# A change to a kernel

A Trainium2 kernel in raw Bass. Each change is traced through the code before it is run; then its result is given, and at the end why.

## The inputs

From the reference program:

~~~python
D_MODEL = 1024
BATCH = 1
SEQ = 512
DEPTH = 2
DEC_BATCH = 1
DEC_SEQ = 512
PAST_LEN = 128
HEAD_DIM = 128
N_MEM = 256
MEM_HEADS = 4
MEM_WIDTH = MEM_HEADS * HEAD_DIM
DIL_GROUPS = ((128, 1), (512, 4), (2048, 16))
DIL_HEADS = 8
DIL_WIDTH = DIL_HEADS * HEAD_DIM
GLA_HEADS = 4
GLA_DK = D_MODEL // 2 // GLA_HEADS
GLA_DV = D_MODEL // GLA_HEADS
GLA_KW = GLA_HEADS * GLA_DK
GLA_VW = GLA_HEADS * GLA_DV
GLA_RANK = 16
GLA_TAU = 16.0
GLA_CHUNK = 64
BRANCH_A = DIL_WIDTH + MEM_WIDTH
BRANCH_B = GLA_VW + MEM_WIDTH
IN_A = 3 * len(DIL_GROUPS) * DIL_WIDTH + MEM_WIDTH + BRANCH_A
IN_B = 2 * GLA_KW + GLA_VW + 2 * GLA_RANK + MEM_WIDTH + BRANCH_B
N_A = (DEPTH + 1) // 2
N_B = DEPTH // 2
EPS = 1e-6
NEG = -1e30
kernel_name = 'hybrid_dilated_gla_memory_encoder'
F32 = jnp.float32
_drawn_inputs = setup_inputs
def setup_inputs(seed: int = 0) -> dict:
    key = jax.random.key(seed)
    ks = jax.random.split(key, 24)
    def w(k, shape, fan_in):
        return jax.random.normal(k, shape, F32) * (fan_in ** -0.5)
    def gain(k, shape):
        return 1.0 + 0.02 * jax.random.normal(k, shape, F32)
    return {
        'x_prompt': jax.random.normal(ks[0], (BATCH, SEQ, D_MODEL), F32),
        'x_sample': jax.random.normal(ks[1], (DEC_BATCH, DEC_SEQ, D_MODEL), F32),
        'mem_prompt': jax.random.normal(ks[2], (BATCH, N_MEM, D_MODEL), F32),
        'mem_sample': jax.random.normal(ks[3], (DEC_BATCH, N_MEM, D_MODEL), F32),
        'a_ln': gain(ks[4], (N_A, D_MODEL)),
        'a_win': w(ks[5], (N_A, D_MODEL, IN_A), D_MODEL),
        'a_mln': gain(ks[6], (N_A, D_MODEL)),
        'a_wmem': w(ks[7], (N_A, D_MODEL, 2 * MEM_WIDTH), D_MODEL),
        'a_wout': w(ks[8], (N_A, BRANCH_A, D_MODEL), BRANCH_A),
        'b_ln': gain(ks[9], (N_B, D_MODEL)),
        'b_win': w(ks[10], (N_B, D_MODEL, IN_B), D_MODEL),
        'b_wg_f': w(ks[11], (N_B, GLA_RANK, GLA_KW), GLA_RANK),
        'b_bg_f': 0.1 * jax.random.normal(ks[12], (N_B, GLA_KW), F32),
        'b_wg_b': w(ks[13], (N_B, GLA_RANK, GLA_KW), GLA_RANK),
        'b_bg_b': 0.1 * jax.random.normal(ks[14], (N_B, GLA_KW), F32),
        'b_onorm': gain(ks[15], (N_B, GLA_DV)),
        'b_mln': gain(ks[16], (N_B, D_MODEL)),
        'b_wmem': w(ks[17], (N_B, D_MODEL, 2 * MEM_WIDTH), D_MODEL),
        'b_wout': w(ks[18], (N_B, BRANCH_B, D_MODEL), BRANCH_B),
        'lnf': gain(ks[19], (D_MODEL,)),
    }
def setup_inputs(seed=0):
    import zlib
    import numpy as np
    out = dict(_drawn_inputs(seed))
    spreads = {}
    factors = {'a_ln': 8.0,
     'a_mln': 8.0,
     'b_ln': 3.149,
     'b_bg_f': 4.2,
     'b_bg_b': 11.96,
     'b_onorm': 55.752,
     'b_mln': 23.995,
     'lnf': 8.049}
    for name, (base, spread) in spreads.items():
        noise = np.random.default_rng([zlib.crc32(name.encode()), seed]).standard_normal(out[name].shape)
        drawn = base * np.exp(spread * noise) if base else spread * noise
        out[name] = __import__('jax').numpy.asarray(drawn.astype(out[name].dtype))
    for name, factor in factors.items():
        out[name] = (out[name] * factor).astype(out[name].dtype)
    return out
~~~

## The kernel

This version passes the check below. Parts that the changes do not touch are left out, as marked.

~~~python
from contextlib import ExitStack
import numpy as np
import concourse.bass as bass
from concourse import mybir
F32 = mybir.dt.float32
F32R = mybir.dt.float32r
U32 = mybir.dt.uint32
ALU = mybir.AluOpType
ACT = mybir.ActivationFunctionType
AX = mybir.AxisListType.X
P = 128
D = 1024
KC = D // P
SEQ = 512
NS = 2
TOK = NS * SEQ
NT = TOK // P
# ... lines 18 to 20 left out
DIL_HEADS = 8
DIL_W = DIL_HEADS * HD
NG = 3
MEM_HEADS = 4
MEM_W = MEM_HEADS * HD
RES = 4
# ... lines 27 to 29 left out
FC = BRANCH // P
GLA_HEADS = 4
GDV = 256
GDK = 128
RANK = 16
# ... lines 35 to 43 left out
PAIRS_HEAD = 5
# ... lines 45 to 48 left out
C_MEM = [0]
C_OUT = [0]
C_LR = C_OUT[0] + KC
C_GLA = C_LR + 1
# ... lines 53 to 58 stand in the diff
def halves(j0, per, h, c):
    return (per // 2) * h + (j0 + c) // 2
def root_start(act, out, var, var_done, root, m):
# ... lines 62 to 64 left out
    act.activation(out, out, ACT.Exp, scale=-0.5).then_inc(root, 1)
# ... lines 66 to 74 left out
def build(nc, A):
    with ExitStack() as top:
        def sb(name, shape, dt=F32, stack=top):
            return stack.enter_context(nc.sbuf_tensor(name, shape, dt))
        def sem(name):
            return top.enter_context(nc.semaphore(name))
# ... lines 81 to 85 left out
        y_scratch = [scratch(f"y_scratch{i}", (FC, P, TOK)) for i in range(2)]
        def ps(name, n):
            return top.enter_context(nc.psum_tensor(name, [P, n], F32))
        z_ps = [ps("z_ps0", 512), ps("z_ps1", 512)]
        s_ps = ps("s_ps", 1024)
# ... lines 91 to 93 left out
        ident = sb("ident", [P, P])
# ... lines 95 to 99 left out
        w_hi = [sb(f"w_hi{i}", [P, FC, P], F32R) for i in range(2)]
        w_lo = [sb(f"w_lo{i}", [P, FC, P], F32R) for i in range(2)]
        ring_in = [sem("ring_in0"), sem("ring_in1")]
        hi_done, lo_done = sem("hi_done"), sem("lo_done")
        z_ready = [sem("z_ready0"), sem("z_ready1")]
        z_free = [sem("z_free0"), sem("z_free1")]
        sum_done, var_done, root, step = (sem("norm_" + n) for n in ("sum_done", "var_done", "root", "step"))
        h_done, hh_done, hl_pool, hl_dve, diag_done, row_done = (
            sem("norm_" + n) for n in ("h_done", "hh_done", "hl_pool", "hl_dve", "diag_done", "row_done"))
# ... lines 109 to 122 left out
        def w_load(sp, w, col, slot, j, nk=KC):
            columns = w_view(w, col)
            need(sp, lo_done, j - 1)
            sp.dma_start(w_raw[slot][:, 0:nk, :], columns).then_inc(ring_in[slot], 16)
        def split_hi(act, j, j_half, slot, nk=KC):
            act.wait_ge(ring_in[slot], 16 * j_half + 16)
            need(act, z_ready[1], j - 1)
            act.activation(w_hi[slot][:, 0:nk, :], w_raw[slot][:, 0:nk, :], ACT.Copy).then_inc(hi_done, 1)
        def split_lo(dve, j, slot, nk=KC):
# ... lines 132 to 141 stand in the diff
            for k in range(nk):
                if arrival is not None:
                    pe.wait_ge(arrival, k + 1)
                pe.matmul(z_ps[s][:, 0:width], w_hi[slot][:, k, :], hi[k][:, tok], start=(k == 0), stop=False)
                pe.matmul(z_ps[s][:, 0:width], w_hi[slot][:, k, :], lo[k][:, tok], start=False, stop=False)
# ... lines 147 to 155 left out
        raw = {"A11": w_raw[0][:, 0:4, :], "A12": w_raw[0][:, 4:8, :], "A21": w_raw[1][:, 0:4, :],
               "A22": w_raw[1][:, 4:8, :], "X": w_raw[0][:, 8:12, :], "Y": w_raw[1][:, 8:12, :]}
        op_raw = [raw[n] for n in ("A11", "X", "A22", "A21", "A11", "A12", "Y")]
        strassen_sems = [nc.alloc_semaphore("dil_" + n) for n in (
            "a22_in", "a21_in", "a11_in", "a12_in", "y22_in", "s_sum", "hi_op", "lo_op", "prod", "z_act", "z_dve")]
# ... lines 161 to 203 left out
        def product(pe, h_hi, h_lo, j, p, i, u, arrival=None):
# ... lines 205 to 231 left out
        eps_col, half_col = sb("eps_col", [P, 1]), sb("half_col", [P, 1])
# ... lines 233 to 239 stand in the diff
            M0 = 3
            TS = NT // NS
            rows = (o_ps, v_ps)
            toks = [slice(s * SEQ, (s + 1) * SEQ) for s in range(NS)]
# ... lines 244 to 249 stand in the diff
                if on_dve(n):
# ... lines 251 to 259 left out
            def act_part(act, square):
                def start(s):
                    root_start(act, rstd[:, tiles[s]], var[:, tiles[s]], var_done, root, M0 + s)
                def high(n):
# ... lines 264 to 282 stand in the diff
                def squares(s):
                    pe.wait_ge(acc_whole, s + 1)
                    for t in range(TS):
                        at = (s * TS + t) * P
                        mm = pe.matmul(sums[s][:, t:t + 1], acc[0][:, at:at + P], ones[:, 0:1], start=True, stop=True)
                    mm.then_inc(sum_done, 1)
                def spread(s):
                    for t in range(TS):
                        pe.wait_ge(diag_done, s * TS + t + 1)
                        pe.matmul(rows[s][:, t * P:(t + 1) * P], ones[:], diag[:, s * TS + t, :], start=True, stop=True)\
# ... lines 293 to 317 stand in the diff
                def whole(s):
                    squares_ready(s)
                    dve.tensor_tensor(acc[0][:, toks[s]], acc[0][:, toks[s]], acc[1][:, toks[s]], ALU.add).then_inc(acc_whole, 1)
                def variance(s):
                    dve.wait_ge(sum_done, s + 1)
                    dve.tensor_scalar(var[:, tiles[s]], sums[s], 1.0 / D, EPS, ALU.mult, ALU.add).then_inc(var_done, 1)
# ... lines 324 to 332 stand in the diff
                        low_part_done(dve, n - NB)
                    if k == 0:
                        dve.wait_ge(row_done, (s + 1) * TS)
                    dve.scalar_tensor_tensor(out=h[n % NB][:], in0=xT[:, k, toks[s]], scalar=gains[:, gain, k:k + 1],
                                             in1=rows[s][:], op0=ALU.mult, op1=ALU.mult).then_inc(h_done, 1)
                def low(n):
                    low_part(dve, n).then_inc(hl_dve, 1)
                split_lo(dve, first_chunk, slot)
                add(0)
# ... lines 342 to 362 stand in the diff
                    if n - 2 >= KC and on_dve(n - 2):
                        low(n - 2)
# ... lines 365 to 369 left out
        def prologue(xa, qkv, h_hi, h_lo, early, st):
            NR, NM = 8, MT // P
            N = NT + NM
            rows, mg, wk = [a[:] for a in early[:NR]], early[NR:NR + 2], [a[:] for a in early[NR + 2:]]
            mt = qkv[:, 4:8, :].rearrange("p a (b i) -> p (a b) i", b=2)
            sums, rstd, var, tmp = (sb(f"an_{n}", [P, N], stack=st) for n in ("sums", "rstd", "var", "tmp"))
# ... lines 376 to 456 left out
                def spread(s):
                    for t in range(4):
                        pe.wait_ge(diag_done, NM + 4 * s + t + 1)
                        pe.matmul(banks[s][:, t * P:(t + 1) * P], ones[:], diag[:, 4 * (1 - s) + t, :], start=True, stop=True)\
                            .then_inc(row_done, 1)
# ... lines 462 to 531 left out
                def high(o):
                    for b in range(2):
                        operand_ready(act, o, b)
                        if o in (3, 4):
                            act.wait_ge(turned, N)
                        if o in (5, 6):
                            act.wait_ge(kv_done, MEM_HEADS)
                        act.activation(h_hi[:, o, 2 * b:2 * b + 2, :], place[o][:, 2 * b:2 * b + 2, :], ACT.Copy).then_inc(hh_done, 1)
# ... lines 540 to 591 left out
                def variance(g):
                    dve.wait_ge(sq_done, 4 * g + 4)
                    dve.tensor_scalar(var[:, GROUPS[g]], sums[:, GROUPS[g]], 1.0 / D, EPS, ALU.mult, ALU.add).then_inc(var_done, 1)
# ... lines 595 to 708 left out
        def evict_act(act, qkv, j, p, i, natural, func=ACT.Copy):
# ... lines 710 to 721 left out
        def dilated(qkv, work, h_hi, h_lo, y_stored, ended):
# ... lines 723 to 1080 left out
            return dil_sems
        def memory_a(qkv, work, mix_stored, mix_count, y_stored, ended):
            with ExitStack() as st:
                m_g, kT = memory_views(work)[:2]
                xT = sb("xb", [P, KC, TOK], stack=st)
# ... lines 1086 to 1091 stand in the diff
                mx, nm, l, rl = (sb("a" + n, [P, 2, 2], stack=st) for n in ("mxm", "nmm", "lm", "rlm"))
                (v_done, qk_done, max_done, neg_done, exp_done, rl_done, p_ready, tr_done,
# ... lines 1094 to 1100 stand in the diff
                    nc.clear_and_free_semaphores(ended)
                @block.sync
                def _(sp):
# ... lines 1104 to 1109 stand in the diff
                        if h < 2:
# ... lines 1111 to 1120 stand in the diff
                    def scores(h, p_):
                        N = NP * h + p_
                        s, b = p_ // 2, p_ % 2 * 512
                        need(pe, exp_done, 2 * N - 2)
                        for t in range(2):
                            tok = s * SEQ + (2 * (p_ % 2) + t) * P
# ... lines 1127 to 1129 left out
                    def values(h, m):
                        if m == 0:
                            pe.wait_ge(wv_in[h % 2], 16 * (h // 2) + 16)
                            need(pe, v_ready, h - 1)
                        for k in range(KC):
                            mm = pe.matmul(z_ps[h % 2][:, m * HD:(m + 1) * HD], m_g[:, k, m * P:(m + 1) * P],
                                           w_raw[h % 2][:, k, :], start=(k == 0), stop=(k == KC - 1))
                        if m == MT // P - 1:
                            mm.then_inc(v_done, 1)
                    def turn_probs(h, p_):
                        N = NP * h + p_
# ... lines 1141 to 1154 left out
                    def rest(h, n):
                        if n == 0:
                            turn_probs(h, 2)
                            weighted_values(h, 0)
                        if n == 1:
                            turn_probs(h, 3)
                        if n == 2:
                            weighted_values(h, 1)
                    def turn_x(b):
                        if b == 0:
                            pe.wait_ge(x_in, 32)
                        if b == 1:
                            pe.wait_ge(v_ready, MEM_HEADS - 1)
                        need(pe, x_moved[b % 2], b // 2)
                        for k in range(4):
                            at = (4 * (b % 2) + k) * P
                            tr = pe.transpose((v_ps, z_ps[0])[b % 2][:, k * P:(k + 1) * P], x_rows[:, b // 2, at:at + P], ident[:])
                        tr.then_inc(x_turned, 1)
                    for h in range(MEM_HEADS):
                        for n in range(4):
                            scores(h, n)
                            values(h, n)
                            if h > 0:
# ... lines 1178 to 1194 stand in the diff
                        N = NP * h + p_
# ... lines 1196 to 1198 left out
                        for t in range(2):
                            act.activation(p[b][:, t, :], s_ps[:, b * 512 + t * NMEM:b * 512 + (t + 1) * NMEM], ACT.Exp,
                                           bias=nm[:, b, t:t + 1], scale=SCALE, accum_out=l[:, b, t:t + 1])\
                                .then_inc(exp_done, 1)
                    def move_probs(h, p_):
                        N = NP * h + p_
# ... lines 1205 to 1207 left out
                            need(act, pv_done, NS * h)
# ... lines 1209 to 1214 stand in the diff
                            need(act, pv_done, NS * h)
                            act.activation(v[:], z_ps[h % 2][:].rearrange("p (t e) -> p t e", e=HD), ACT.Copy).then_inc(v_ready, 1)
# ... lines 1217 to 1222 left out
                    for h in range(MEM_HEADS):
                        for n in range(4):
                            if h > 0:
                                rest(h - 1, n)
# ... lines 1227 to 1232 stand in the diff
                            .then_inc(x_moved[1], 1)
                    rest(MEM_HEADS - 1, 0)
                    move_x(1)
# ... lines 1236 to 1245 stand in the diff
                    def softmax_in(h, p_):
                        N = NP * h + p_
# ... lines 1248 to 1253 left out
                    def softmax_out(h, p_):
                        N = NP * h + p_
# ... lines 1256 to 1262 left out
                    def finish(h, s):
# ... lines 1264 to 1266 left out
                        tok = slice(s * SEQ, (s + 1) * SEQ)
                        dve.tensor_tensor(y[:, tok], o_ps[:], qkv[:, 2 * h + 1, tok], ALU.mult).then_inc(y_done, 1)
                    def rest(h, n):
                        if n == 1:
# ... lines 1271 to 1282 stand in the diff
                            .then_inc(x_moved[0], 1)
                    move_x(0)
                    move_x(2)
                    move_x(4)
                    rest(MEM_HEADS - 1, 1)
# ... lines 1288 to 1297 stand in the diff
        def memory_b(qm, gm, m_g, wkv, parts, mix_stored, y_stored):
            with ExitStack() as st:
# ... lines 1300 to 1303 left out
                y_raw = [sb(f"bm_raw{b}", [P, TOK], stack=st) for b in range(2)]
# ... lines 1305 to 1320 left out
                    def fetch(f):
                        sp.wait_ge(mix_stored, 32 * (f // 2) + 32)
                        need(sp, yl, f - 1)
                        sp.dma_start(y_raw[f % 2][:], y_scratch[1][f]).then_inc(y_in[f % 2], 16)
# ... lines 1325 to 1334 left out
                def _(pe):
                    def keys(h, part):
# ... lines 1337 to 1345 stand in the diff
                        s, b = p_ // 2, p_ % 2 * 512
                        if p_ == 0:
                            pe.wait_ge(k_moved, h + 1)
                        need(pe, exp_done, 2 * N - 2)
                        for t in range(2):
                            tok = s * SEQ + (2 * (p_ % 2) + t) * P
# ... lines 1352 to 1354 left out
                    def values(h, m):
                        if m == 0:
                            need(pe, v_ready, h - 1)
                        for k in range(KC):
                            mm = pe.matmul(z_ps[h % 2][:, m * HD:(m + 1) * HD], m_g[:, k, m * P:(m + 1) * P],
                                           wkv[h % 2][:, 1, k, :], start=(k == 0), stop=(k == KC - 1))
                        if m == MT // P - 1:
                            mm.then_inc(v_done, 1)
                    def turn_probs(h, p_):
                        N = NP * h + p_
# ... lines 1365 to 1378 left out
                    def rest(h, n):
                        if n == 0:
                            turn_probs(h, 2)
                            weighted_values(h, 0)
                        if n == 1:
# ... lines 1384 to 1403 stand in the diff
                        N = NP * h + p_
# ... lines 1405 to 1411 left out
                    def move_probs(h, p_):
                        N = NP * h + p_
# ... lines 1414 to 1420 left out
                    def high(f):
                        act.wait_ge(y_in[f % 2], 16 * (f // 2) + 16)
                        act.activation(parts[:, f, :], y_raw[f % 2][:], ACT.Copy).then_inc(yh, 1)
# ... lines 1424 to 1449 left out
                def _(dve):
                    def move_keys(h):
                        dve.wait_ge(k_done, h + 1)
                        dve.tensor_copy(kT[:, h, :], v_ps[:]).then_inc(k_moved, 1)
                    def softmax_in(h, p_):
                        N = NP * h + p_
# ... lines 1456 to 1461 left out
                    def softmax_out(h, p_):
                        N = NP * h + p_
# ... lines 1464 to 1470 left out
                    def finish(h, s):
# ... lines 1472 to 1474 left out
                        tok = slice(s * SEQ, (s + 1) * SEQ)
                        dve.tensor_tensor(y[:, tok], o_ps[:], gm[h][:, tok], ALU.mult).then_inc(y_done, 1)
                    def low(f):
                        dve.wait_ge(yh, f + 1)
                        dve.tensor_tensor(parts[:, NY + f, :], y_raw[f % 2][:], parts[:, f, :].bitcast(F32), ALU.subtract)\
                            .then_inc(yl, 1)
                    def rest(h, n):
                        if n == 1:
                            finish(h, 0)
                        if n == 3:
                            finish(h, 1)
                    move_keys(0)
# ... lines 1487 to 1492 stand in the diff
                            if h == 0 and n == 0:
# ... lines 1494 to 1511 stand in the diff
            res_in2 = sem(f"{tag}out_res_in2")
            sq_done, acc_done = sem(f"{tag}out_sq_done"), sem(f"{tag}out_acc_done")
            w = A[tag + "_wout"][0]
            C0 = C_OUT[i]
            last_stage = i == 1
            PAIRS = KC // 2
            TAIL = FC - 2
# ... lines 1519 to 1524 stand in the diff
                    g = f - ready
                    need(sp, yl, g + 1 - NB)
# ... lines 1527 to 1574 left out
            def _(pe):
# ... lines 1576 to 1578 left out
                def step(b, f):
                    pe.wait_ge(lo_done, C0 + b + 1)
                    need(pe, yl, f - ready + 1)
                    for s in range(NS):
                        out, tok = first_banks[b][s], slice(s * SEQ, (s + 1) * SEQ)
                        pe.matmul(out, w_hi[(C0 + b) % 2][:, f, :], y_hi[f][:, tok], start=(f == 0), stop=False)
                        pe.matmul(out, w_hi[(C0 + b) % 2][:, f, :], y_lo[f][:, tok], start=False, stop=False)
                        mm = pe.matmul(out, w_lo[(C0 + b) % 2][:, f, :], y_hi[f][:, tok], start=False, stop=(f == FC - 1))
                        if f == FC - 1:
                            mm.then_inc(z_ready[s], 1)
                for s in range(NS):
# ... lines 1590 to 1596 stand in the diff
                with pe.Fori(1, PAIRS - 1) as d2:
                    pair(d2)
                c, slot = C0 + KC - 1, (C0 + KC - 1) % 2
# ... lines 1600 to 1602 left out
                def last(f):
                    if f == 0:
                        pe.wait_ge(z_free[1], c)
                    tok = slice(SEQ, TOK)
# ... lines 1607 to 1696 left out
        with ExitStack() as layer:
            qkv = sb("qkv", [P, 8, TOK], stack=layer)
            y_stored = dil_stored
            work = sb("work", [P, KC * TOK], stack=layer)
            with ExitStack() as st:
# ... lines 1702 to 1708 left out
                h_hi, h_lo = (sb(n, [P, OPS, 4, SEQ], F32R, stack=st) for n in ("ah_hi", "ah_lo"))
# ... lines 1710 to 1716 stand in the diff
            with ExitStack() as inner:
                sb("xb_home", [P, KC, TOK], stack=inner)
# ... lines 1719 to 1726 stand in the diff
                qm, gm, m_g, wkv = gla(hi, lo, gate, y_stored, keep)
                memory_b(qm, gm, m_g, wkv, h_parts, y_stored, mem_stored[1])
            xb = sb("xc", [P, KC, TOK], stack=layer)
# ... lines 1730 to 1738 stand in the diff
    rows = [sb(f"f_rows{i}", [P, D], stack=st) for i in range(NR)]
    turned, moved0, moved1 = (sem("f_" + n) for n in ("turned", "moved0", "moved1"))
    moved = (moved0, moved1)
    stored = [sem(f"f_stored{i}") for i in range(NR)]
    M0, W0 = 5, NS
    TS = NT // NS
    tiles = [slice(s * TS, (s + 1) * TS) for s in range(NS)]
    toks = [slice(s * SEQ, (s + 1) * SEQ) for s in range(NS)]
# ... lines 1747 to 1808 left out
        def variance(s):
            dve.wait_ge(sum_done, W0 + s + 1)
            dve.tensor_scalar(var[:, tiles[s]], sum_ps[s][:, 0:TS], 1.0 / D, EPS, ALU.mult, ALU.add).then_inc(var_done, 1)
# ... lines 1812 to 1834 left out
def make_gla(nc, A, env):
    sb, sem, unit, w_load = env["sb"], env["sem"], env["unit"], env["w_load"]
    split_hi, split_lo, silu_pair = env["split_hi"], env["split_lo"], env["silu_pair"]
    z_ps, s_ps, t_ps, o_ps, v_ps = env["z_ps"], env["s_ps"], env["t_ps"], env["o_ps"], env["v_ps"]
    z_ready, z_free, ident, ones = env["z_ready"], env["z_free"], env["ident"], env["ones"]
    carrier, gains, load_key_value = env["carrier"], env["gains"], env["load_key_value"]
    mt_scratch, m_row_scratch = env["mt_scratch"], env["m_row_scratch"]
    w_raw, onorm, eps_col, y_scratch = env["w_raw"], env["onorm"], env["eps_col"], env["y_scratch"]
# ... lines 1843 to 1851 left out
    def stage(hi, lo, gate, y_stored, keep):
        with ExitStack() as st:
# ... lines 1854 to 1874 left out
            lrT = sb("g_lrT", [2 * RANK, TOK], stack=st)
# ... lines 1876 to 1898 left out
            def toks(s):
                return slice(s * SEQ, (s + 1) * SEQ)
            def chunk(h, c):
                return C_GLA + GLA_C * h + c
            def slot_of(c):
                return (C_GLA + c) % 2
# ... lines 1905 to 1935 left out
            def _(pool):
# ... lines 1937 to 1952 left out
                def rest(h, n):
                    if n == 4:
                        squares(h, 0)
                    if n == 5:
                        squares(h, 1)
# ... lines 1958 to 1971 left out
                for n in range(8):
                    rest(GLA_HEADS - 1, n)
                pool.wait_ge(wg_in, 32 * (GLA_HEADS + 1))
            @block.tensor
            def _(pe):
                def gates(h):
                    pe.wait_ge(wg_in, 32 * h + 32)
                    need(pe, kd_ready, 2 * h)
                    for d, dst in enumerate((s_ps, t_ps)):
                        for s in range(NS):
                            mm = pe.matmul(dst[:, toks(s)], wg[:, d, :], lrT[:, toks(s)], start=True, stop=True)
                        mm.then_inc(x_done, 1)
                def level(h, i):
                    dst = (s_ps, t_ps)[i % 2]
                    if i == 0:
                        for s in range(NS):
                            pe.wait_ge(z_free[s], chunk(h, K) + 1)
# ... lines 1989 to 2070 left out
                def head(h, before):
                    for n in range(SLOTS):
                        c = n // 2
# ... lines 2074 to 2080 stand in the diff
                            gates(h)
# ... lines 2082 to 2098 left out
            def _(act):
# ... lines 2100 to 2128 left out
                def move_keys(h):
                    act.wait_ge(lev_done, NLD * (h + 1))
                    for d, src in enumerate((s_ps, t_ps)):
                        act.activation(kd[:, d, :, :], src[:].rearrange("p (t e) -> p t e", e=P), ACT.Copy)\
                            .then_inc(kd_ready, 1)
# ... lines 2134 to 2144 left out
                def rest(h, n):
                    if n == 1:
                        move_keys(h)
                    if n in (4, 5):
                        move_outputs(h, n - 4)
                    if n in (6, 7):
                        root(h, n - 6)
# ... lines 2152 to 2169 left out
                def head(h, before):
                    for n in range(SLOTS):
# ... lines 2172 to 2185 left out
                        if n == 9:
                            query_exps(h)
# ... lines 2188 to 2194 stand in the diff
                act.preload_act_table_set("natural_log_exp_and_others")
# ... lines 2196 to 2436 left out
~~~

## The check

Each version is built for the chip and then run in the instruction-level simulator with its race detector on. The run must end, and the outputs must be finite and agree with the reference within bounds. A version can fail by a data race, a semaphore race, a deadlock, NaN or inf, wrong values, a read of memory that it has not written, or a refusal by the build. The simulator fills memory that was never written with NaN and refuses most reads of bytes that still belong to an earlier tile. The race detector takes semaphore waits and drains, with what follows from them, as order. Queue order serves between TensorE's matmuls and transposes, except in the row-tile case below; on another engine it does not order a compute instruction's write after an earlier compute instruction's read, whatever the distance. It also counts as data races, when nothing orders them, two engines on one PSUM bank and 32-partition quadrant, reads included; two matmuls from different row tiles of one tiling mode into one bank and quadrant; and two Pool instructions in which different Q7 cores both read or both write the same 16 partitions, the cores being counted from each operand's start partition. A wait on an engine's compute instruction covers its earlier compute instructions. Most reads of SBUF or PSUM bytes last written under another tensor's name are refused, padding included.

## Change 1, to the kernel above

~~~diff
--- before.py
+++ after.py
@@ -53,6 +53,8 @@
 C_MEM.append(C_GLA + GLA_HEADS * GLA_C)
 C_OUT.append(C_MEM[1] + 2 * MEM_HEADS)
 C_END = C_OUT[1] + KC
+AHEAD = 4
+EARLY = 6
 def need(engine, semaphore, count):
     if not isinstance(count, int) or count > 0:
         engine.wait_ge(semaphore, count)
@@ -132,10 +134,10 @@
             dve.wait_ge(hi_done, j + 1)
             dve.tensor_tensor(w_lo[slot][:, 0:nk, :], w_raw[slot][:, 0:nk, :],
                               w_hi[slot][:, 0:nk, :].bitcast(F32), ALU.subtract).then_inc(lo_done, 1)
-        def unit(pe, j, slot, s, hi, lo, width=SEQ, nk=KC, arrival=None):
+        def unit(pe, j, slot, s, hi, lo, width=SEQ, nk=KC, arrival=None, free=None):
             if s == 0:
                 pe.wait_ge(lo_done, j + 1)
-            need(pe, z_free[s], j)
+            need(pe, z_free[s], j if free is None else free)
             tok = slice(s * width, (s + 1) * width)
             if not isinstance(hi, list):
                 hi, lo = [hi[:, k, :] for k in range(nk)], [lo[:, k, :] for k in range(nk)]
@@ -233,7 +235,7 @@
         cell = [sb("cell0", [P, 1]), sb("cell1", [P, 1])]
         eps_set = sem("eps_set")
         def norm_b(xT, acc, gain, hi, lo, first_chunk, st):
-            NB, N = 4, NS * KC
+            NB, N = 8, NS * KC
             rstd, var, tmp = (sb(f"bn_{n}", [P, NT], stack=st) for n in ("rstd", "var", "tmp"))
             diag = sb("bn_diag", [P, NT, P], stack=st)
             h = [sb(f"bn_h{i}", [P, SEQ], stack=st) for i in range(NB)]
@@ -244,6 +246,7 @@
             sums = [t_ps[:, s * SEQ:s * SEQ + TS] for s in range(NS)]
             tiles = [slice(s * TS, (s + 1) * TS) for s in range(NS)]
             slot = first_chunk % 2
+            ranks = [s_ps[:, t] for t in toks]
             def on_dve(n):
                 return n % 4 == 3
             def low_part_done(eng, n):
@@ -264,19 +267,24 @@
                     s, k = n // KC, n % KC
                     act.wait_ge(h_done, n + 1)
                     act.activation(hi[:, k, toks[s]], h[n % NB][:], ACT.Copy).then_inc(hh_done, 1)
+                def diagonals(s):
+                    act.wait_ge(step, 4 * (M0 + s + 1))
+                    for t in range(s * TS, (s + 1) * TS):
+                        act.activation(diag[:, t, :], ident[:], ACT.Copy, scale=rstd[:, t:t + 1]).then_inc(diag_done, 1)
                 split_hi(act, first_chunk, first_chunk // 2, slot)
                 square(0)
                 start(0)
-                high(0)
-                high(1)
+                diagonals(0)
+                for n in range(4):
+                    high(n)
                 square(1)
-                high(2)
-                high(3)
                 high(4)
+                split_hi(act, first_chunk + 1, (first_chunk + 1) // 2, 1 - slot)
+                high(5)
                 start(1)
-                for n in range(5, KC):
-                    high(n)
-                split_hi(act, first_chunk + 1, (first_chunk + 1) // 2, (first_chunk + 1) % 2)
+                high(6)
+                high(7)
+                diagonals(1)
                 for n in range(KC, N):
                     high(n)
             def pe_part(pe, last):
@@ -293,25 +301,33 @@
                             .then_inc(row_done, 1)
                 def low_rank(s, k):
                     low_part_done(pe, s * KC + k)
-                    pe.matmul(z_ps[s][:], w_hi[slot][:, k, :], hi[:, k, toks[s]], start=(k == 0), stop=False)
-                    pe.matmul(z_ps[s][:], w_hi[slot][:, k, :], lo[:, k, toks[s]], start=False, stop=False)
-                    mm = pe.matmul(z_ps[s][:], w_lo[slot][:, k, :], hi[:, k, toks[s]], start=False, stop=(k == KC - 1))
+                    pe.matmul(ranks[s], w_hi[slot][:, k, :], hi[:, k, toks[s]], start=(k == 0), stop=False)
+                    pe.matmul(ranks[s], w_hi[slot][:, k, :], lo[:, k, toks[s]], start=False, stop=False)
+                    mm = pe.matmul(ranks[s], w_lo[slot][:, k, :], hi[:, k, toks[s]], start=False, stop=(k == KC - 1))
                     if k == KC - 1:
                         mm.then_inc(z_ready[s], 1)
+                def queries():
+                    pe.wait_ge(lo_done, first_chunk + 2)
+                    pe.wait_ge(z_free[0], first_chunk)
+                    for k in range(KC):
+                        pe.matmul(z_ps[0][:], w_hi[1 - slot][:, k, :], hi[:, k, toks[0]], start=(k == 0), stop=False)
+                        pe.matmul(z_ps[0][:], w_hi[1 - slot][:, k, :], lo[:, k, toks[0]], start=False, stop=False)
+                        mm = pe.matmul(z_ps[0][:], w_lo[1 - slot][:, k, :], hi[:, k, toks[0]], start=False, stop=(k == KC - 1))
+                    mm.then_inc(z_ready[0], 1)
                 for f in range(FC):
                     last(f)
-                    if f == 4:
+                    if f == 3:
                         squares(0)
-                    if f == FC - 2:
+                    if f == 7:
                         spread(0)
                 pe.wait_ge(lo_done, first_chunk + 1)
-                pe.wait_ge(z_free[0], first_chunk)
                 for k in range(KC):
                     low_rank(0, k)
-                    if k == 1:
+                    if k == 2:
                         squares(1)
-                spread(1)
-                pe.wait_ge(z_free[1], first_chunk)
+                    if k == KC - 2:
+                        spread(1)
+                queries()
                 for k in range(KC):
                     low_rank(1, k)
             def dve_part(dve, add, squares_ready):
@@ -324,9 +340,6 @@
                 def refine(s):
                     c = tiles[s]
                     root_refine(dve, rstd[:, c], var[:, c], tmp[:, c], root, step, M0 + s)
-                    dve.wait_ge(step, 4 * (M0 + s + 1))
-                    for t in range(s * TS, (s + 1) * TS):
-                        dve.tensor_scalar(diag[:, t, :], ident[:], rstd[:, t:t + 1], None, ALU.mult).then_inc(diag_done, 1)
                 def piece(n):
                     s, k = n // KC, n % KC
                     if n >= NB:
@@ -342,21 +355,19 @@
                 whole(0)
                 variance(0)
                 refine(0)
-                piece(0)
-                piece(1)
+                for n in range(4):
+                    piece(n)
                 add(1)
-                piece(2)
+                piece(4)
                 whole(1)
-                piece(3)
-                piece(4)
-                variance(1)
                 low(3)
                 piece(5)
+                piece(6)
+                variance(1)
+                piece(7)
                 refine(1)
-                piece(6)
-                piece(7)
                 low(7)
-                split_lo(dve, first_chunk + 1, (first_chunk + 1) % 2)
+                split_lo(dve, first_chunk + 1, 1 - slot)
                 for n in range(KC, N + 2):
                     if n < N:
                         piece(n)
@@ -1086,6 +1097,7 @@
                 x_rows = sb("ax_rows", [P, NT, D], stack=st)
                 x_in, x_turned, x_moved0, x_moved1 = (sem("amem_" + n) for n in ("x_in", "x_turned", "x_moved0", "x_moved1"))
                 x_moved = (x_moved0, x_moved1)
+                y_first = sb("am_raw", [P, TOK], stack=st)
                 v = sb("avm", [P, MT // P, HD], stack=st)
                 p = [sb(f"apm{b}", [P, 2, NMEM], stack=st) for b in range(2)]
                 pT = [sb(f"apmT{s}", [P, 2, SEQ], stack=st) for s in range(NS)]
@@ -1094,7 +1106,10 @@
                  pt_ready, v_ready, pv_done, y_done) = (sem("amem_" + n) for n in (
                      "v_done", "qk_done", "max_done", "neg_done", "exp_done", "rl_done",
                      "p_ready", "tr_done", "pt_ready", "v_ready", "pv_done", "y_done"))
+                parts = sb("ay_b", [P, 2 * AHEAD, TOK], F32R, stack=st)
+                y_in, yh, yl = (sem("amem_" + n) for n in ("y_in", "yh", "yl"))
                 NP = 4
+                CHUNK_AT, WEIGHTS_AT = {2: 0, 5: 1, 9: 2, 12: 3}, 13
                 block = st.enter_context(nc.Block())
                 @block.gpsimd
                 def _(pool):
@@ -1104,6 +1119,13 @@
                     def store(h):
                         sp.wait_ge(y_done, NS * h + NS)
                         sp.dma_start(y_scratch[0][h + (FC - MEM_HEADS)], y[:]).then_inc(y_stored, 16)
+                    def fetch(f):
+                        need(sp, yl, f)
+                        sp.dma_start(y_first[:], y_scratch[0][f]).then_inc(y_in, 16)
+                    sp.wait_ge(mix_stored, mix_count)
+                    fetch(0)
+                    for s, n in enumerate(("x_prompt", "x_sample")):
+                        sp.dma_start(x_rows[:, 4 * s:4 * s + 4, :], A[n][0].rearrange("(t p) d -> p t d", p=P)).then_inc(x_in, 16)
                     for h in range(MEM_HEADS):
                         b = h % 2
                         sp.wait_ge(v_done, h + 1)
@@ -1111,10 +1133,9 @@
                             sp.dma_start(w_raw[b][:, 0:KC, :], w_view(A["a_wmem"][0], MEM_W + (h + 2) * HD)).then_inc(wv_in[b], 16)
                         else:
                             sp.dma_start(w_raw[b][:], w_view(A["a_wout"][0], b * P)).then_inc(ring_in[b], 16)
+                        if h + 1 < AHEAD:
+                            fetch(h + 1)
                         store(h)
-                        if h == 0:
-                            for s, n in enumerate(("x_prompt", "x_sample")):
-                                sp.dma_start(x_rows[:, 4 * s:4 * s + 4, :], A[n][0].rearrange("(t p) d -> p t d", p=P)).then_inc(x_in, 16)
                     sp.wait_ge(mix_stored, mix_count)
                 @block.tensor
                 def _(pe):
@@ -1178,17 +1199,37 @@
                                 rest(h - 1, n)
                             if n >= 2:
                                 turn_probs(h, n - 2)
+                    def project(s, f):
+                        if f == 0:
+                            pe.wait_ge(lo_done, C_OUT[0] + 1)
+                            pe.wait_ge(exp_done, 2 * NP * MEM_HEADS - 2 + 2 * s)
+                        pe.wait_ge(yl, f + 1)
+                        slot, tok = C_OUT[0] % 2, slice(s * SEQ, (s + 1) * SEQ)
+                        pe.matmul(s_ps[:, tok], w_hi[slot][:, f, :], parts[:, f, tok], start=(f == 0), stop=False)
+                        pe.matmul(s_ps[:, tok], w_hi[slot][:, f, :], parts[:, AHEAD + f, tok], start=False, stop=False)
+                        pe.matmul(s_ps[:, tok], w_lo[slot][:, f, :], parts[:, f, tok], start=False, stop=False)
                     turn_x(0)
                     turn_x(1)
+                    project(0, 0)
                     rest(MEM_HEADS - 1, 0)
-                    for b in range(2, 6):
-                        turn_x(b)
+                    turn_x(2)
+                    turn_x(3)
+                    project(0, 1)
+                    turn_x(4)
+                    turn_x(5)
                     rest(MEM_HEADS - 1, 1)
-                    for b in range(6, 10):
-                        turn_x(b)
+                    project(0, 2)
+                    turn_x(6)
+                    turn_x(7)
+                    project(0, 3)
+                    turn_x(8)
+                    turn_x(9)
                     rest(MEM_HEADS - 1, 2)
-                    for b in range(10, 2 * NT):
-                        turn_x(b)
+                    for f in range(AHEAD):
+                        project(1, f)
+                        if f < 3:
+                            turn_x(10 + 2 * f)
+                            turn_x(11 + 2 * f)
                 @block.scalar
                 def _(act):
                     def exps(h, p_):
@@ -1209,6 +1250,9 @@
                         act.activation(pT[s][:, :, b * 256:(b + 1) * 256],
                                        t_ps[:, b * 512:(b + 1) * 512].rearrange("p (m q) -> p m q", q=256),
                                        ACT.Copy).then_inc(pt_ready, 1)
+                    def high(f):
+                        act.wait_ge(y_in, 16 * f + 16)
+                        act.activation(parts[:, f, :], y_first[:], ACT.Copy).then_inc(yh, 1)
                     def rest(h, n):
                         if n == 0:
                             act.wait_ge(v_done, h + 1)
@@ -1227,6 +1271,10 @@
                             exps(h, n)
                             if n == 3:
                                 move_probs(h, 0)
+                            if 4 * h + n in CHUNK_AT:
+                                high(CHUNK_AT[4 * h + n])
+                            if 4 * h + n == WEIGHTS_AT:
+                                split_hi(act, C_OUT[0], 0, 0, nk=FC)
                     def move_x(b):
                         act.wait_ge(x_turned, b + 1)
                         act.activation(xT[:, 4:8, b // 2 * P:(b // 2 + 1) * P], z_ps[0][:].rearrange("p (k i) -> p k i", k=4), ACT.Copy)\
@@ -1236,10 +1284,12 @@
                     rest(MEM_HEADS - 1, 1)
                     move_x(3)
                     move_x(5)
+                    move_x(7)
                     rest(MEM_HEADS - 1, 2)
+                    move_x(9)
                     act.wait_ge(v_done, MEM_HEADS)
-                    split_hi(act, C_OUT[0], 0, 0, nk=FC)
-                    for b in range(7, 2 * NT, 2):
+                    split_hi(act, C_OUT[0] + 1, 0, 1, nk=FC)
+                    for b in range(11, 2 * NT, 2):
                         move_x(b)
                 @block.vector
                 def _(dve):
@@ -1271,12 +1321,20 @@
                             finish(h, 0)
                         if n == 3:
                             finish(h, 1)
+                    def low(f):
+                        dve.wait_ge(yh, f + 1)
+                        dve.tensor_tensor(parts[:, AHEAD + f, :], y_first[:], parts[:, f, :].bitcast(F32), ALU.subtract)\
+                            .then_inc(yl, 1)
                     for h in range(MEM_HEADS):
                         for n in range(4):
                             softmax_in(h, n)
                             if h > 0:
                                 rest(h - 1, n)
                             softmax_out(h, n)
+                            if 4 * h + n in CHUNK_AT:
+                                low(CHUNK_AT[4 * h + n])
+                            if 4 * h + n == WEIGHTS_AT:
+                                split_lo(dve, C_OUT[0], 0, nk=FC)
                     def move_x(b):
                         dve.wait_ge(x_turned, b + 1)
                         dve.tensor_copy(xT[:, 0:4, b // 2 * P:(b // 2 + 1) * P], v_ps[:].rearrange("p (k i) -> p k i", k=4))\
@@ -1288,10 +1346,11 @@
                     move_x(6)
                     move_x(8)
                     rest(MEM_HEADS - 1, 3)
-                    split_lo(dve, C_OUT[0], 0, nk=FC)
-                    for b in range(10, 2 * NT, 2):
+                    move_x(10)
+                    split_lo(dve, C_OUT[0] + 1, 1, nk=FC)
+                    for b in range(12, 2 * NT, 2):
                         move_x(b)
-            return xT
+            return xT, parts
         def load_key_value(sp, wkv, h):
             for c in range(2):
                 sp.dma_start(wkv[h % 2][:, c, :, :], w_view(A["b_wmem"][0], c * MEM_W + h * HD)).then_inc(wkv_in[h % 2], 16)
@@ -1337,9 +1396,9 @@
                         if part == 0:
                             pe.wait_ge(wkv_in[h % 2], 32 * (h // 2) + 32)
                             need(pe, k_moved, h)
-                        for k in range(2 * part, 2 * part + 2):
+                        for k in range(3 * part, min(3 * part + 3, KC)):
                             mm = pe.matmul(v_ps[:], wkv[h % 2][:, 0, k, :], m_g[:, k, :], start=(k == 0), stop=(k == KC - 1))
-                        if part == 3:
+                        if part == 2:
                             mm.then_inc(k_done, 1)
                     def scores(h, p_):
                         N = NP * h + p_
@@ -1384,20 +1443,37 @@
                             turn_probs(h, 3)
                         if n == 2:
                             weighted_values(h, 1)
-                    for n in range(4):
+                    def project(s, fs):
+                        if fs[0] == 0:
+                            pe.wait_ge(lo_done, C_OUT[1] + 1)
+                            pe.wait_ge(v_ready, MEM_HEADS - 1 + s)
+                        slot, tok = C_OUT[1] % 2, slice(s * SEQ, (s + 1) * SEQ)
+                        for f in fs:
+                            pe.wait_ge(yl, f + 1)
+                            pe.matmul(z_ps[s][:], w_hi[slot][:, f, :], parts[:, f, tok], start=(f == 0), stop=False)
+                            pe.matmul(z_ps[s][:], w_hi[slot][:, f, :], parts[:, NY + f, tok], start=False, stop=False)
+                            pe.matmul(z_ps[s][:], w_lo[slot][:, f, :], parts[:, f, tok], start=False, stop=False)
+                    for n in range(3):
                         keys(0, n)
+                    values(0, 0)
                     for h in range(MEM_HEADS):
                         for n in range(4):
                             scores(h, n)
-                            values(h, n)
+                            if h + n > 0:
+                                values(h, n)
                             if h > 0:
                                 rest(h - 1, n)
                             if n >= 2:
                                 turn_probs(h, n - 2)
-                            if h + 1 < MEM_HEADS:
+                            if h + 1 < MEM_HEADS and n < 3:
                                 keys(h + 1, n)
-                    for n in range(3):
-                        rest(MEM_HEADS - 1, n)
+                    project(0, range(3))
+                    rest(MEM_HEADS - 1, 0)
+                    project(0, range(3, EARLY))
+                    rest(MEM_HEADS - 1, 1)
+                    project(1, range(3))
+                    rest(MEM_HEADS - 1, 2)
+                    project(1, range(3, EARLY))
                 @block.scalar
                 def _(act):
                     def exps(h, p_):
@@ -1487,6 +1563,8 @@
                     for h in range(MEM_HEADS):
                         for n in range(4):
                             softmax_in(h, n)
+                            if n == 3 and h + 1 < MEM_HEADS:
+                                move_keys(h + 1)
                             if h > 0:
                                 rest(h - 1, n)
                             softmax_out(h, n)
@@ -1494,18 +1572,16 @@
                                 split_lo(dve, C_OUT[1] + 1, (C_OUT[1] + 1) % 2, nk=FC)
                             if chunk_at(4 * h + n) is not None:
                                 low(chunk_at(4 * h + n))
-                            if n == 3 and h + 1 < MEM_HEADS:
-                                move_keys(h + 1)
                     rest(MEM_HEADS - 1, 1)
                     rest(MEM_HEADS - 1, 3)
                     low(NY - 1)
-        def output_projection(i, xT, acc, acc_last, y_a, y_b, end, st, ready=0):
+        def output_projection(i, xT, acc, acc_last, y_a, y_b, end, raw, st, ready):
             tag = "ab"[i]
             end_sp, end_act, end_pe, end_dve, end_pool = end
-            y_hi, y_lo = ([y_a[:, KC * part + f, :] for f in range(KC)] + [y_b[:, (FC - KC) * part + f, :] for f in range(FC - KC)]
-                          for part in range(2))
+            in_a, in_b = ([[y_[:, n * part + f, :] for f in range(n)] for part in range(2)] for y_, n in ((y_a, KC), (y_b, FC - KC)))
+            y_hi, y_lo = (in_b[part] + in_a[part] if i == 0 else in_a[part] + in_b[part] for part in range(2))
             NB = 3
-            y_raw = [sb(tag + "y_raw", [P, TOK], stack=st), acc_last, y]
+            y_raw = [raw, acc_last, y]
             res = sb(tag + "res", [P, 2, TOK], stack=st) if i == 1 else None
             y_in = [sem(f"{tag}y_in{b}") for b in range(NB)]
             yh, yl, res_in = (sem(f"{tag}out_" + n) for n in ("yh", "yl", "res_in"))
@@ -1519,6 +1595,8 @@
             block = st.enter_context(nc.Block())
             rin = (res_in, res_in2)
             first_banks = [[z_ps[s][:] for s in range(NS)], [s_ps[:, s * SEQ:(s + 1) * SEQ] for s in range(NS)]]
+            if i == 0:
+                first_banks.reverse()
             @block.sync
             def _(sp):
                 for f in range(ready, FC):
@@ -1590,7 +1668,8 @@
                     pe.wait_ge(z_free[s], C0)
                 for f in range(TAIL):
                     for b in range(2):
-                        step(b, f)
+                        if not (b == 0 and f < (EARLY if last_stage else AHEAD)):
+                            step(b, f)
                 for b in range(2):
                     for f in range(TAIL, FC):
                         step(b, f)
@@ -1710,7 +1789,7 @@
                 with ExitStack() as inner:
                     pro_sems = prologue(work[:].rearrange("p (k t) -> p k t", k=KC), qkv, h_hi, h_lo, rows + mg + wk, inner)
                 dil_sems = dilated(qkv, work, h_hi, h_lo, y_stored, pro_sems)
-            xb = memory_a(qkv, work, y_stored, 16 * DIL_HEADS, y_stored, dil_sems + strassen_sems)
+            xb, y_first = memory_a(qkv, work, y_stored, 16 * DIL_HEADS, y_stored, dil_sems + strassen_sems)
         with ExitStack() as layer:
             h_parts = sb("b_parts", [P, 2 * KC, TOK], F32R, stack=layer)
             hi, lo = h_parts[:, 0:KC, :], h_parts[:, KC:2 * KC, :]
@@ -1719,8 +1798,10 @@
                 acc = [sb(f"xb_acc{b}", [P, TOK], stack=inner) for b in range(2)]
                 with ExitStack() as st:
                     end = norm_b(xb, acc, 2, hi, lo, C_LR, st)
-                    y_b = sb("ay_b", [P, 2 * FC - 2 * KC, TOK], F32R, stack=st)
-                    output_projection(0, xb, *acc, h_parts, y_b, end, st)
+                    y_raw = sb("ay_raw", [P, TOK], stack=st)
+                    sb("ay_room", [P, 4616], stack=st)
+                    sb("ay_home", [P, 2 * AHEAD, TOK], stack=st)
+                    output_projection(0, xb, *acc, h_parts, y_first, end, y_raw, st, ready=AHEAD)
             y_stored = sem("gla_y_stored")
             with ExitStack() as keep:
                 gate = sb("g_gate", [P, 2, TOK], stack=keep)
@@ -1730,9 +1811,10 @@
             acc = [sb(f"xc_acc{b}", [P, TOK], stack=layer) for b in range(2)]
             with ExitStack() as st:
                 y_b = sb("by_b", [P, 2 * FC - 2 * KC, TOK], F32R, stack=st)
+                y_raw = sb("by_raw", [P, TOK], stack=st)
                 end = final_norm(A, xb, acc, sb, sem, st, ident, ones, (s_ps, t_ps), (o_ps, v_ps), x_scaled, acc_whole,
                                  sum_done, var_done, root, step)
-                output_projection(1, xb, *acc, h_parts, y_b, end, st, ready=2 * GLA_HEADS)
+                output_projection(1, xb, *acc, h_parts, y_b, end, y_raw, st, ready=2 * GLA_HEADS)
 def final_norm(A, xT, acc, sb, sem, st, ident, ones, turn_ps, sum_ps, x_scaled, acc_whole, sum_done, var_done, root, step):
     NR = 6
     rstd, var, tmp = (sb("f_" + n, [P, NT], stack=st) for n in ("rstd", "var", "tmp"))
@@ -2074,7 +2156,8 @@
                         if before is not None and n == 3:
                             states(before, 4)
                             states(before, 5)
-                        unit(pe, chunk(h, c), slot_of(c), n % 2, hi, lo)
+                        if before is not None or n > 0:
+                            unit(pe, chunk(h, c), slot_of(c), n % 2, hi, lo, free=C_LR if before is None and n == 1 else None)
                         if before is not None:
                             rest(before, n)
                         if n == 1:
@@ -2188,7 +2271,7 @@
                             need(act, y_done, 4 * h)
                 for s in range(NS):
                     act.wait_ge(z_ready[s], C_LR + 1)
-                    act.activation(lrT[:, toks(s)], z_ps[s][0:2 * RANK, :], ACT.Copy).then_inc(z_free[s], 1)
+                    act.activation(lrT[:, toks(s)], s_ps[0:2 * RANK, toks(s)], ACT.Copy).then_inc(z_free[s], 1)
                 head(0, None)
                 with act.Fori(1, GLA_HEADS) as h:
                     head(h, h - 1)
~~~

### Trace

1. Hunks in order.
   - Constants AHEAD=4 and EARLY=6.
   - `unit` gains `free`.
   - norm_b: NB goes 4 to 8, `ranks` lives in s_ps, ACT takes the diagonals, PE gets `queries()` into z_ps[0], and DVE is reordered.
   - memory_a: y_first, parts, y_in/yh/yl, early `project` into s_ps, and both output weight chunks split.
   - memory_b: keys in three parts, early `project` into z_ps, `move_keys` earlier.
   - output_projection: `raw`, y_hi/y_lo order, reversed first banks, skipped steps.
   - Layers: ay_room/ay_home reserve space; by_raw.
   - GLA PE: `unit` skipped at head 0, n=0, and `free=C_LR` at n=1.
   - GLA ACT: lrT evicted from s_ps.

2. Can y_first be overwritten early? `fetch(f)` has `need(sp, yl, f)`, and low(f-1) comes after high(f-1) through yh. fetch(1) follows v_done 1 (step 3), used at step 5. fetch(2) follows v_done 2 and store(0), whose y_done 2 comes at step 7; used at 9. fetch(3) follows v_done 3 and store(1), y_done 4 at step 11; used at 12. No cycle.

3. Does `parts` keep its bytes? After xb, memory_a places 32768 (x_rows) + 4096 + 2048 + 4096 + 8192 = 51200, then four 16-byte tensors, 128 bytes if padded to 32: 51328. After xb_home come 8192 (acc) + 96 + 4096 (diag) + 16384 (h) + 4096 (ay_raw) + 18464 (room) = 51328. ay_home starts on the same byte. The reads use the handle that wrote, so the name matches.

4. Space: 65536 + 32768 + 51328 + 32768 = 182400. The six weight buffers of 6144 add 36864, giving 219264; y, ident and ones add about 5120, giving 224384, below 229376. The passing code already holds qkv and work 65536, h_hi/h_lo at seven operands 114688, and the same weights, 217088 before the small ones, so a 208 KiB limit is not what it meets. Some top-level sizes are left out.

5. Early projection indices: in memory_a, hi is parts[f] and lo is parts[4+f]. `in_b` with n=4 gives the same, and `in_b + in_a` puts f=0..3 first. PE skips b=0, f<4, and b=0 is now s_ps after the reverse. `exp_done` 30 and 32 (2·4·4-2+2s) release each s_ps bank. In memory_b, f<6 lands in z_ps[s], released by v_ready 3 and 4. These agree. Chunk C_OUT[0]+1 is now split in memory_a; whether output_projection's left-out lines also split it, or depend on `ready`, is not shown.

6. norm_b, possible cycle: ACT diagonals(0) waits for step 16, from DVE refine(0), whose root comes from start(0), earlier on ACT. DVE pieces 0..3 wait for row_done 4, from spread(0) at f=7. ACT then runs square(1), high(4), and the split waits for z_ready[1]≥8, given by the last chunk. squares(1) after k=2 needs acc_whole 2, which DVE reaches before low(3). variance(1), start(1), refine(1), diagonals(1) follow; high(7) needs piece(7), which precedes refine(1). low(7) waits for hh_done 8, given before diagonals(1). The chain moves.

7. Is s_ps free for `low_rank`? PE waits for acc_whole 1 in squares(0) before bank 0, and acc_whole 2 in squares(1) before bank 1, so the adds that drained the chunks are done. `queries()` waits for z_free[0]≥8 and lo_done 10 (first_chunk=8), and every k of s=0 was awaited by low_rank(0, k). Both close.

8. GLA start, semaphore values: C_LR=8, C_GLA=9. After norm_b, z_ready[0]=10 (low rank plus queries) and z_ready[1]=9. z_free[0] and z_free[1] stand at 8. ACT then waits `z_ready[s], C_LR + 1` and runs `act.activation(lrT[:, toks(s)], s_ps[0:2 * RANK, toks(s)], ACT.Copy).then_inc(z_free[s], 1)`, giving 9 on each.

9. Who tells PE that lrT is written? `gates` reads `lrT[:, toks(s)]` and writes `dst` = s_ps, then t_ps. Its waits are `pe.wait_ge(wg_in, 32 * h + 32)`, which covers the gate weights' DMA, and `need(pe, kd_ready, 2 * h)`, which at h=0 emits nothing. Line 2080 is `if n == 1:` and the next printed line is `gates(h)`, so nothing stands between.

10. Before the change, head 0 ran unit(9, s=0) with `need(z_free[0], 9)` and unit(9, s=1) with `need(z_free[1], 9)` before gates(0). Those two waits were the order for both halves of lrT. Now n=0 runs no unit, and n=1 passes `free=C_LR`, so `need(pe, z_free[1], 8)`, already met by chunk 7. `if s == 0` also drops the lo_done wait. PE therefore reaches gates(0) with neither z_free at 9 ordered before it.

11. Could another wait supply it? `queries()` asked for z_free[0]≥8 only. The unit's own 24 matmuls take time but give no order against ACT. A block boundary precedes ACT's evictions and so cannot cover them. The lines just before PE's first `head` call are left out; none is known to wait. Two conflicts result: PE reads lrT against ACT's write, and PE writes s_ps against ACT's read of s_ps partitions 0..31, in the same bank and quadrant. The Trainium skill's PSUM page says such pairs must be guarded by a semaphore per bank and quadrant.

12. A middle trip: for h≥1, units at n=0 and n=1 keep their full waits, so only head 0 is exposed. At head 0, n=2, unit(10, s=0) waits for z_free[0]≥10, too late for gates(0). In simulated time ACT's two short copies probably finish under the 24 matmuls, so lrT would hold good values; what remains is the unordered pair that the detector reports.

13. Weighing: the layout, the early projections and the norm_b handshakes hold. The removed z_free waits were gates(0)'s guard for lrT, and the printed lines put nothing in their place, for lrT or for s_ps. The unseen split of chunk 1 is only a doubt. The forecast is a data race between PE's gates(0) and ACT's lrT eviction.

Verdict before the run: it fails with a data race (chance of passing: 12 in 100).

### Result

The version failed with a data race.

~~~text
RaceCondition: Single-core race (core 0)
READ(g_lrT) without proper synchronization with prior op WRITE(g_lrT) which is Activation instruction #916, but this READ is only synchronized with Activation instructions through #915.
Prior Instruction I-8761 : ACT Activation wait:S[z_ready0]>=9 out=[dt.float32@g_lrT_set:[[1024, 32], [1, 512]]] in=[dt.float32@s_ps_set:[[1024, 32], [1, 512]], 0, 1, 0] func=ActivationFunctionType.Copy  update:S[z_free0]++1
Current Instruction I-7306 :  PE Matmult wait:S[gla_wg_in]>=32 out=[dt.float32@s_ps_set:[[1024, 128], [1, 512]]] in=[dt.float32@g_lrT_set:[[1024, 32], [1, 512]], dt.float32@g_wg_set:[[256, 32], [1, 128]]] start_tensor_calc=True stop_tensor_calc=True tile_size=(32, 128) tile_position=(0, 0) 
~~~

## Trying a fix

Step 10 found this fault: PE's Matmult I-7306 waits only for gla_wg_in>=32, while ACT's I-8761 writes g_lrT and raises z_free0. Before gates(0), PE needs both z_free semaphores at C_LR + 1, which also orders its s_ps writes after ACT's reads.

~~~diff
--- before.py
+++ after.py
@@ -2162,4 +2162,7 @@
                             rest(before, n)
                         if n == 1:
+                            if before is None:
+                                for s in range(NS):
+                                    pe.wait_ge(z_free[s], C_LR + 1)
                             gates(h)
                         if n == 9:
~~~

The two waits order ACT's lrT evictions before gates(0), for lrT and for both s_ps banks. ACT needs only z_ready at 9, which norm_b already supplied, so no cycle appears; the later z_free increments follow the counted ones on ACT. The early unit at n=1 stays ahead of the waits, and no space is added. The remaining risk is a second fault in the later GLA, memory_b or output lines that this race hid. Chance of passing: 77 in 100.

The patched version passed the check.

The run bears out that waits for both `z_free` semaphores at `C_LR + 1` before `gates(0)` close the race, and no later fault showed in the simulator; the patched version was not run on a chip. The patch cures the fault and keeps `queries()`, the skipped unit and the early start at n = 1. It gives up little: the first gate matmul, which reads half 0 alone, also waits for half 1. The try says that PE needs both semaphores, which is more than the rule asks: ACT evicts half 0 before half 1, and a wait on an engine's compute instruction covers its earlier compute instructions, so `z_free[1]` at `C_LR + 1` alone covers both halves. Leaving out `free=C_LR` would also supply that wait, in the n = 1 unit, but it would give up the early start (not run).

## Why change 1 failed

The deciding rule, from the check text, is that waits and drains order two engines, while the time that other work takes does not. Before the change, `need(pe, z_free[s], j)` with j = 9 in both units of head 0 protected `gates(0)`. A chip is exposed too: `lrT` can be read stale, and an overlap in one bank and quadrant raises `PSUM_COLLISION`. The n = 1 unit's matmuls probably hide this (not run).

The trace in hindsight. The forecast was right. Steps 9 and 10 decided it, and both hold. Of the recounted numbers, the `z_ready` counts of 10 and 9 and the `z_free` counts of 8, then 9, hold, as do the space totals 51328, 182400 and 219264.

Step 11's doubt about left-out lines before PE's first `head` is settled: the message says that PE is synchronised with ACT only through #915. Its second pair, the `s_ps` overwrite, is not named by the message; the patched version's waits order it as well. Step 12's timing remark is a guess. Step 7's claim about drained banks rests partly on left-out adds, and step 5 left the split of the second output chunk open. The patched version keeps both and meets no fault there.

To carry over. When a change drops or weakens a `z_free` wait, or moves a result to another PSUM tensor, list every later reader of what the evicting engine wrote (here `gates(0)` reading `lrT`) and every later writer of the new bank, and find for each a wait or a drain that orders it after the eviction: a wait for the eviction's own count, for a later compute instruction or drain of the evicting engine, or for something that follows from either.
